# A change to a kernel

A Trainium2 kernel in raw Bass. Each change is traced through the code before it is run; then its result is given, and at the end why.

## The inputs

From the reference program:

~~~python
D_MODEL = 1024
BATCH = 1
SEQ = 256
DEPTH = 2
N_GROUPS = 4
GROUP_HEADS = 4
GROUP_WIDTH = D_MODEL // N_GROUPS
HEAD_DIM = GROUP_WIDTH // GROUP_HEADS
MIX_WIDTH = N_GROUPS * GROUP_WIDTH
CONV_WIDTH = 3
RWKV_DECAY_RANK = 64
RWKV_ICLR_RANK = 64
RWKV_GATE_RANK = 128
RWKV_GN_EPS = 64e-5
RET_CHUNK = 128
MLA_Q_RANK = 384
MLA_KV_RANK = 128
MLA_NOPE = 64
MLA_ROPE = 32
MLA_V = 64
ATTN_BLOCK = 128
D_FF = 2816
ROPE_BASE = 10000.0
NORM_EPS = 1e-6
MAX_POS_OFFSET = 4096
IN_SPLITS = (
    GROUP_WIDTH, GROUP_WIDTH, GROUP_WIDTH,
    GROUP_WIDTH, GROUP_WIDTH, GROUP_WIDTH,
    RWKV_DECAY_RANK, RWKV_DECAY_RANK,
    RWKV_ICLR_RANK, RWKV_ICLR_RANK,
    RWKV_GATE_RANK,
    GROUP_WIDTH, GROUP_WIDTH, GROUP_WIDTH, GROUP_WIDTH,
    MLA_Q_RANK, MLA_KV_RANK + MLA_ROPE,
)
IN_WIDTH = sum(IN_SPLITS)
N_MIXERS = 2
N_POOL_LAYERS = (DEPTH + 1) // 2
N_DN_LAYERS = DEPTH // 2
RMS_EPS = 1e-6
POOL_WINDOWS = (2, 4, 8, 16)
POOL_GROUPS = len(POOL_WINDOWS)
DN_CONV = 4
def setup_inputs(seed=0):
    out = dict(first_inputs(seed))
    for name, value in second_inputs(seed + 1).items():
        if name != "x":
            out[name + "_2"] = value
    return out
def setup_inputs(seed=0):
    import zlib
    import numpy as np
    out = dict(_drawn_inputs(seed))
    spreads = {}
    factors = {'rwkv_w2_f': 22.199,
     'rwkv_w2_b': 8.0,
     'rwkv_a2_b': 2.682,
     'rwkv_k_k': 87.629,
     'rwkv_lnx_b': 5.166,
     'ret_gn_g': 3.316,
     'mla_q_a_norm': 8.0,
     'mla_kv_a_norm': 4.969,
     'moe_router_b_2': 5.485,
     'rwkv_k_a': 2.718,
     'rwkv_lnx_g': 2.687}
    for name, (base, spread) in spreads.items():
        noise = np.random.default_rng([zlib.crc32(name.encode()), seed]).standard_normal(out[name].shape)
        drawn = base * np.exp(spread * noise) if base else spread * noise
        out[name] = __import__('jax').numpy.asarray(drawn.astype(out[name].dtype))
    for name, factor in factors.items():
        out[name] = (out[name] * factor).astype(out[name].dtype)
    return out
~~~

## The kernel

This version passes the check below. Parts that the changes do not touch are left out, as marked.

~~~python
from contextlib import ExitStack
import numpy as np
import concourse.bass as bass
from concourse import mybir
F32 = mybir.dt.float32
F32R = mybir.dt.float32r
BF16 = mybir.dt.bfloat16
I32 = mybir.dt.int32
U32 = mybir.dt.uint32
ALU = mybir.AluOpType
ACT = mybir.ActivationFunctionType
AX = mybir.AxisListType
# ... lines 13 to 18 left out
FF = 2816
EF = 3584
GW = 256
FG = FF // GW
EG = EF // GW
E = 8
IN_W = 3488
TILE = C * GW
RAW = 6
SPLIT = 3
# ... lines 29 to 69 left out
    for b in (1, 2, 4, 8, 16, 32):
        low.append((i[:, None] // (2 * b) == i[None, :] // (2 * b)) & ((i[:, None] // b) % 2 == 1)
                   & ((i[None, :] // b) % 2 == 0))
    j = np.arange(64)
    put("low64", np.tile(np.concatenate([m[:64, :64] for m in low], 1), (2, 1)))
    put("up64", np.tile(np.concatenate([m[:64, :64].T for m in low], 1), (2, 1)))
    put("strict_low64", np.tile(j[:, None] > j[None, :], (2, 1)))
    put("strict_up64", np.tile(j[:, None] < j[None, :], (2, 1)))
    put("incl_low64", np.tile(j[:, None] >= j[None, :], (2, 1)))
    put("incl_up64", np.tile(j[:, None] <= j[None, :], (2, 1)))
    put("incl_up", blk & (i[:, None] <= i[None, :]))
    r = np.zeros((P, P))
    for h in range(2):
        for j in range(32):
            r[h * 64 + 32 + j, h * 64 + j] = -1
            r[h * 64 + j, h * 64 + 32 + j] = 1
    put("rot64", r)
    r = np.zeros((96, 96))
    for j in range(16):
        r[64 + 16 + j, 64 + j] = -1
        r[64 + j, 64 + 16 + j] = 1
    put("rot96", r)
    put("reset", np.tile((np.arange(S) % 64 != 0)[None], (P, 1)))
    inv = np.zeros((P, 2), np.float32)
    inv[:, 0] = np.power(np.float32(10000.0), -(i % 32).astype(np.float32) / np.float32(32))
    inv[64:96, 1] = np.power(np.float32(10000.0), -((i[64:96] - 64) % 16).astype(np.float32) / np.float32(16))
    put("inv", inv)
    put("tri", i[:, None] < i[None, :])
    put("iota", np.tile(i[None], (P, 1)))
    sm = np.zeros((P, 16), np.float32)
    sm[:, SMALL["eps"]] = EPS
    sm[:, SMALL["gn_eps"]] = 64e-5
    sm[:, SMALL["half_pi"]] = np.pi / 2
    sm[:, SMALL["one"]] = 1.0
    put("small", sm)
    return c
def vectors(inputs):
    rows = [np.asarray(inputs[name])[l].reshape(n, P) for l in range(DEPTH) for name, n in LAYER_VECS]
    rows += [np.asarray(inputs[name]).reshape(n, P) for name, n in SECOND_VECS]
    return np.ascontiguousarray(np.concatenate(rows, 0).T)
def retention_decay():
    i = np.arange(S)
    g = np.log(1.0 - 2.0 ** (-5.0 - np.arange(4)))
    return np.exp(g[:, None, None] * np.abs(i[None, :, None] - i[None, None, :])).astype(np.float32)
BAND_W = S + P
def pool_bands():
    t = np.arange(S)
    bands = np.zeros((P, 4, BAND_W), np.float32)
    for g, width in enumerate((2, 4, 8, 16)):
        back = t[None, :] - t[:, None]
        m = np.where((back >= 0) & (back < width), 1.0 / np.minimum(t + 1, width)[None, :], 0.0) - np.eye(S)
        bands[:, g, 0:S] = m[0:P]
        bands[:, g, S:] = m[P:, P:]
    return bands
FLAGS = ["arrived", "consts", "x_in", "vecs", "x_part", "sq_part", "mean", "root", "y_part", "scaled", "transposed", "norm_hi", "row_made", "row_taken",
         "xt_ready", "pos_in", "angles", "decay_in", "grow_in", "x_out"]
LAYER_FLAGS = ["in_act", "in_dve", "ret_put", "mla_put", "k_copied", "ret_gated", "rk_vsb", "part_y", "part_added", "rot", "roped", "ret_scores", "ret_decayed", "ret_o", "ret_sq", "ret_ms", "ret_rt", "mla_w", "mla_sq",
               "mla_ms", "mla_rt", "mla_normed", "qkv", "qk_copied", "mla_rot", "mla_roped", "mla_scores", "mla_max",
               "mla_exp", "probs_normed", "probs_tr", "probs_t", "mla_o",
               "rk_w", "rk_tanh", "rk_logits", "rk_sig", "rk_kk2", "rk_knorm", "rk_cums", "rk_exps", "rk_var",
               "rk_std", "rk_kx", "rk_vps", "rk_ab", "rk_mLB", "rk_mtok", "rk_mMK", "rk_eLT", "rk_eLB", "rk_etok",
               "rk_eMK", "rk_X", "rk_Xsb", "rk_wu", "rk_wsb", "rk_usb", "rk_h", "rk_gp", "rk_gsb", "rk_s",
               "rk_ssb", "rk_prodd", "rk_bonus", "rk_y", "rk_dev", "rk_sqd", "rk_yn", "rk_yT"]
SOLVE_FLAGS = ["sol_T0", "sol_T1", "sol_TT0", "sol_TT1", "sol_y0", "sol_y1", "sol_ysb0", "sol_ysb1", "sol_z0", "sol_z1"]
SECOND_FLAGS = ["pooled", "pool_u0", "pool_u", "pool_m", "pool_hi", "pool_w", "pool_r", "x_final", "narrow_in", "narrow_hi", "narrow_lo", "narrow_sum", "narrow_row", "narrow_done", "dn_z0", "dn_z", "dn_sp", "dn_tap", "dn_gc", "dn_eg",
                "dn_tail", "dn_conv", "dn_silu", "dn_sq", "dn_ss", "dn_rt", "dn_gr", "dn_unit", "dn_turned",
                "dn_taken", "dn_diag", "dn_spread", "dn_gram", "dn_L", "dn_Lt", "dn_LTs", "dn_qks", "dn_qkt", "dn_qkTs",
                "dn_dec", "dn_exp", "dn_w", "dn_u", "dn_ws", "dn_us", "dn_a", "dn_as", "dn_r", "dn_rs", "dn_s",
                "dn_o", "dn_sqd", "dn_on", "dn_oT", "dn_om", "dn_om2", "dn_or", "dn_hi", "sel", "ranks", "top", "top_exp", "picked", "pick_turned", "gathered", "gather_hi",
                "bank_read", "y_made", "y_taken", "back"]
WORK = 10368
LAYER_PLAN = ['ffn1', 'mix_in', 'rwkv', 'out', 'ffn2']
APART = ("rwkv", "dn_in", "dn_core")
SECOND_PLAN = ['pool', 'ffn3', 'dn_in', 'dn_core', 'dn_out', 'route', 'moe', 'final2']
def build(nc, a, out):
    with ExitStack() as ctx:
        def sb(name, shape, dt=F32):
            return ctx.enter_context(nc.sbuf_tensor(name, shape, dt))
        def sem(name):
            return ctx.enter_context(nc.semaphore(name))
        con = sb("con", [P, NCONST])
        x = sb("x", [P, TT, D])
        vec = sb("vec", [P, DEPTH * NLV + NSV])
        raw = sb("raw", [P, RAW, TILE])
        whi = sb("whi", [P, SPLIT, TILE], F32R)
        wlo = sb("wlo", [P, SPLIT, TILE], F32R)
        xboth = sb("xboth", [P, C, 2, S], F32R)
        xhi, xlo = xboth[:, :, 0, :], xboth[:, :, 1, :]
        hhi = sb("hhi", [P, 2, 2, S], F32R)
        hlo = sb("hlo", [P, 2, 2, S], F32R)
        work = sb("work", [P, WORK])
        U = sb("U", [P, 32, S])
        rope = sb("rope", [P, 4, S])
        pos = sb("pos", [P, S], I32)
        turn = sb("turn", [P, TT, P])
        nar_row = sb("nar_row", [16, S])
        tiny = sb("tiny", [P, 128])
        dn_tiny = sb("dn_tiny", [P, 288])
        dn_rows = sb("dn_rows", [P, 16])
        nar = sb("nar", [P, C * 16])
        nar_hi = sb("nar_hi", [P, C * 16], F32R)
        nar_lo = sb("nar_lo", [P, C * 16], F32R)
        ids = sb("ids", [1, 16], I32)
        idx_u = sb("idx_u", [P, TT, E], U32)
        zero = sb("zero", [P, HALF], BF16)
        ps = ctx.enter_context(nc.psum_tensor("ps", [P, 8, HALF], F32))
        def const(name, lo=0, n=None, p=P):
            s, w = CONST[name]
            return con[0:p, s + lo:s + lo + (w if n is None else n)]
        def small(name, p=P):
            return const("small", SMALL[name], 1, p)
        sil = work[:, 0:2 * 512].rearrange("p (a b) -> p a b", a=2)
        hid = work[:, 1024:1536]
        xs = work[:, 1536:1536 + TT * D].rearrange("p (t d) -> p t d", t=TT)
        raw_landed = [sem(f"raw_landed{i}") for i in range(RAW)]
        raw_free = [sem(f"raw_free{i}") for i in range(RAW)]
        hi_ready = [sem(f"hi_ready{i}") for i in range(RAW)]
        far_landed = [sem(f"far_landed{i}") for i in range(FAR)]
        far_free = [sem(f"far_free{i}") for i in range(FAR)]
        split_ready = [sem(f"split_ready{i}") for i in range(SPLIT)]
# ... lines 190 to 203 left out
        staged = [sem(f"stage{i}") for i in range(max(len(LAYER_FLAGS), len(SECOND_FLAGS)))]
        for names in (LAYER_FLAGS, SECOND_FLAGS):
# ... lines 206 to 211 left out
        def take(eng, s, n=1):
            eng.wait_ge(s, n)
            eng.sem_clear(s)
# ... lines 215 to 222 left out
        def raw_slot(n):
            return raw[:, n % RAW, :], raw_landed[n % RAW], raw_free[n % RAW]
# ... lines 225 to 229 left out
        def load_apart(sp, n, src):
            take(sp, raw_free[n % RAW])
            dst = raw[:, n % RAW, :].rearrange("p (c a f) -> p c a f", c=C, a=2)
            for i in range(2):
                sp.dma_start(dst[:, :, i, :], src[:, :, 3 * i * P:(3 * i + 1) * P]).then_inc(raw_landed[n % RAW], 16)
        def cols(w, row0, col0, width=GW, blocks=C):
            return w[bass.ds(row0, blocks * P), bass.ds(col0, width)].rearrange("(c p) f -> p c f", p=P)
        def split_hi(act, n, width=TILE, landed=16, slot_of=raw_slot):
# ... lines 238 to 240 left out
            act.copy(whi[:, n % SPLIT, 0:width], buf[:, 0:width]).then_inc(hi_ready[n % RAW], 1)
        def split_lo(dve, n, width=TILE, slot_of=raw_slot):
            buf, _, free_ = slot_of(n)
            dve.tensor_tensor(wlo[:, n % SPLIT, 0:width], buf[:, 0:width], whi[:, n % SPLIT, 0:width],
                              ALU.subtract).then_inc(split_ready[n % SPLIT], 1)
# ... lines 246 to 304 left out
        def norm_vector(dve, gain, first):
            scale_vector(dve)
            for c in range(C):
# ... lines 308 to 310 left out
                dve.scalar_tensor_tensor(out=xlo[:, c, :], in0=turned_x(c, first), scalar=gain(c), in1=xhi[:, c, :],
                                         op0=ALU.mult, op1=ALU.subtract).then_inc(f["xt_ready"], 1)
# ... lines 313 to 345 left out
        def enter_vector(dve, gain, splits=None):
            for c in range(C):
# ... lines 348 to 352 left out
                dve.scalar_tensor_tensor(out=xlo[:, c, :], in0=turned_x(c, FFN_BANK), scalar=gain(c), in1=xhi[:, c, :],
                                         op0=ALU.mult, op1=ALU.subtract).then_inc(f["xt_ready"], 1)
# ... lines 355 to 423 left out
        def refill_vector(dve, n):
            take(dve, hi_ready[(n - 1 + SPLIT) % RAW])
            split_lo(dve, n - 1 + SPLIT)
        PASSES = ((whi, 0), (wlo, 0), (whi, 1))
        def take_split(pe, n):
            take(pe, split_ready[n % SPLIT])
        def wide_fresh(pe, n, first_bank):
            take_split(pe, n)
            wait_xt(pe, 0)
            for c in range(C):
                for b in range(2):
# ... lines 435 to 437 left out
                    pe.matmul(ps[:, first_bank + b, :], whi[:, n % SPLIT, at], xboth[:, c].rearrange("p a t -> p (a t)"),
                              start=(c == 0), stop=False, skip_group_check=True)
                    mm = pe.matmul(ps[:, first_bank + b, 0:S], wlo[:, n % SPLIT, at], xhi[:, c, :], start=False,
                                   stop=(c == C - 1), skip_group_check=True)
            return mm
        def wide(pe, n, first_bank):
            take_split(pe, n)
            for b in range(2):
                for c in range(C):
                    pe.matmul(ps[:, first_bank + b, :], whi[:, n % SPLIT, c * GW + b * P:c * GW + (b + 1) * P],
                              xboth[:, c].rearrange("p a t -> p (a t)"), start=(c == 0), stop=False, skip_group_check=True)
                for c in range(C):
                    mm = pe.matmul(ps[:, first_bank + b, 0:S], wlo[:, n % SPLIT, c * GW + b * P:c * GW + (b + 1) * P],
# ... lines 451 to 525 left out
        def ffn_vector(dve, n, groups):
            def add_hi(dst, first_bank):
                return dve.tensor_tensor(two(dst), two_parts(first_bank)[0], two(dst), ALU.add)
            def refill(m):
                take(dve, hi_ready[m % RAW])
# ... lines 531 to 541 left out
            def make_hidden(q):
# ... lines 543 to 546 left out
                dve.tensor_tensor(hlo[:, q], two(hid), hhi[:, q], ALU.subtract).then_inc(hid_ready[q], 1)
# ... lines 548 to 587 left out
        def start_vector(dve):
            for i in range(RAW):
                dve.sem_inc(raw_free[i], 1)
# ... lines 591 to 600 left out
        def first_splits_vector(dve):
            for i in range(SPLIT - 1):
                take(dve, hi_ready[i])
# ... lines 604 to 623 left out
        def rope_tables_pool(pool):
# ... lines 625 to 630 left out
            for k, shift in ((COS64, 0.25), (SIN64, 0.0), (COS96, 0.25), (SIN96, 0.0)):
# ... lines 632 to 638 left out
                pool.tensor_scalar(turns, turns, magic, None, ALU.subtract)
# ... lines 640 to 656 left out
        IN_TILES = -(-IN_W // GW)
# ... lines 658 to 691 left out
        def project_vector(dve, n, total, dst, rows=lambda j: slice(0, P), width=lambda j: TILE, ahead=lambda j: None):
            for j in range(-(-total // GW)):
                ahead(j)
                m = n + j
                take(dve, hi_ready[(m + SPLIT) % RAW])
                dve.tensor_copy(dst[rows(j), 2 * j + 1, :], ps[rows(j), 2 * (m % SPLIT) + 1, 0:S])
                split_lo(dve, m + SPLIT, width(j + SPLIT))
        def add_out(part, name, row0=lambda l: l * D, early=lambda act: None, mean_ahead=False, begin=lambda dve: None):
# ... lines 700 to 714 left out
            def vector(dve, n, l):
                begin(dve)
                for j in range(tiles - 1):
                    refill_vector(dve, n + j + 1)
# ... lines 719 to 722 left out
        def in_starts(j):
            return ((0, P), (P, P)) if j < IN_TILES - 1 else ((0, P), (64, 96))
        V_TILE, APART_TILE = 10, 9
        def in_width(p):
            return C * tile_width(IN_ORDER[p], IN_W) if p < IN_TILES else TILE
        def in_landed(p):
            return 32 if p < IN_TILES and IN_ORDER[p] == APART_TILE else 16
# ... lines 730 to 732 left out
        ret_sq = ret_tmp[:, 2:4, :]
        ret_rt = ret_tmp[:, 0:2, :]
        ret_g = U[:, U_RG:U_RG + 4:3, :]
        QD = 96
        mla_sq = work[:, 0:1024].rearrange("p (b t) -> p b t", b=4)
# ... lines 738 to 753 left out
        def put_part(dve, i, src):
            dve.tensor_copy(hhi[:, i], src)
            dve.drain()
            dve.tensor_tensor(hlo[:, i], src, hhi[:, i], ALU.subtract)
# ... lines 758 to 776 left out
        def mix_in_stream(sp, n, l):
# ... lines 778 to 784 left out
            return n + IN_TILES
        def mla_sums_tensor(pe):
            pe.wait_ge(f["mla_sq"], 1)
            for c in range(3):
                pe.matmul(half_of(3, 0), const("ones"), mla_sq[:, c, :], start=(c == 0), stop=(c == 2))
            pe.matmul(half_of(3, 1), const("ones"), mla_sq[:, 3, :], start=True, stop=True).then_inc(f["mla_ms"], 1)
        def mla_project_tensor(pe):
            pe.wait_ge(f["mla_w"], 32)
# ... lines 793 to 803 left out
        def mla_rot_tensor(pe):
            pe.wait_ge(f["qk_copied"], 1)
            pe.wait_ge(f["k_copied"], 1)
# ... lines 807 to 810 left out
        def ret_rot_tensor(pe):
            pe.wait_ge(f["in_act"], 6)
            pe.wait_ge(f["in_dve"], 5)
            for i in range(4):
                mm = pe.matmul(half_of(6 + i // 2, i % 2), const("rot64"), U[:, U_RQ + i, :], start=True, stop=True)
            mm.then_inc(f["rot"], 1)
        def mla_scores_tensor(pe):
            pe.wait_ge(f["mla_roped"], 1)
            for h in range(4):
                if h == 3:
                    pe.wait_ge(f["roped"], 1)
# ... lines 822 to 825 left out
        def ret_scores_tensor(pe):
            pe.wait_ge(f["roped"], 2)
            for h in range(4):
# ... lines 829 to 834 left out
                mm.then_inc(f["ret_scores"], 1)
        def ret_out_tensor(pe):
            for h in range(4):
                pe.wait_ge(f["ret_decayed"], h + 1)
# ... lines 839 to 841 left out
                if h % 2:
                    mm.then_inc(f["ret_o"], 1)
        def ret_sums_tensor(pe):
            pe.wait_ge(f["ret_sq"], 1)
            pe.wait_ge(f["mla_exp"], 4)
            for b in range(2):
                mm = pe.matmul(half_of(6, b), const("bdones"), ret_sq[:, b, :], start=True, stop=True)
            mm.then_inc(f["ret_ms"], 1)
        def mla_turn_tensor(pe):
            for h in range(4):
                pe.wait_ge(f["probs_normed"], h + 1)
                if h == 3:
                    pe.wait_ge(f["ret_rt"], 1)
# ... lines 855 to 867 left out
        def mix_in_tensor(pe, n, l):
# ... lines 869 to 890 left out
            return n + IN_TILES
        def mix_in_loads(act, l):
            act.dma_start(decay, a["decay"].rearrange("h (t p) i -> p h t i", p=P)).then_inc(f["decay_in"], 16)
            act.dma_start(mla_qb, flat2(a["mla_q_b"])[bass.ds(l * 384, 384), :]
                          .rearrange("(c p) n -> p c n", p=P)).then_inc(f["mla_w"], 16)
            act.dma_start(mla_kvb, flat2(a["mla_kv_b"])[bass.ds(l * P, P), :]).then_inc(f["mla_w"], 16)
        def mix_in_scalar(act, n, l):
# ... lines 898 to 902 left out
            for p, j in enumerate(IN_ORDER):
                if p == 3:
                    act.wait_ge(f["in_dve"], 2)
                    act.wait_ge(f["in_act"], 3)
                    act.activation(mla_sq, U[:, U_QA:U_QA + 4, :], ACT.Square).then_inc(f["mla_sq"], 1)
# ... lines 908 to 914 left out
                elif p == 6:
                    act.wait_ge(f["qkv"], 1)
                    act.copy(K[0:64, :, :], halves_of(5, 2, slice(0, 64))).then_inc(f["k_copied"], 1)
                elif p == 8:
                    act.wait_ge(f["in_dve"], 7)
                    act.activation(ret_g, ret_g, ACT.Silu).then_inc(f["ret_gated"], 1)
# ... lines 921 to 928 left out
                elif p == 11:
                    act.wait_ge(f["ret_o"], 2)
                    act.activation(ret_sq, halves_of(7, 1), ACT.Square).then_inc(f["ret_sq"], 1)
                    act.wait_ge(f["ret_ms"], 1)
                    act.activation(ret_rt, halves_of(6, 1), ACT.Sqrt, bias=small("eps"), scale=1.0 / 64) \
                       .then_inc(f["ret_rt"], 1)
# ... lines 935 to 939 left out
                elif p == 13:
                    act.wait_ge(f["rk_kk2"], 1)
                    act.activation(by_pair(rk_Kt[0]).rearrange("p b t -> p (b t)"), ps[:, 2, :], ACT.Sqrt).then_inc(f["rk_knorm"], 1)
                    act.wait_ge(f["in_act"], 12)
# ... lines 944 to 947 left out
                act.copy(U[:, 2 * j, :], half_of(m % SPLIT, 0)).then_inc(f["in_act"], 1)
                split_hi(act, m + SPLIT, in_width(p + SPLIT), in_landed(p + SPLIT))
            return n + IN_TILES
# ... lines 951 to 959 left out
        def mla_copy_vector(dve):
            dve.wait_ge(f["qkv"], 1)
            dve.wait_ge(f["in_dve"], 3)
# ... lines 963 to 980 left out
        def ret_rope_vector(dve):
            q = U[:, U_RQ:U_RQ + 4, :]
            dve.wait_ge(f["rot"], 1)
            dve.tensor_tensor(ret_tmp, halves_of(6, 2), bc(rope[:, SIN64, :], 4), ALU.mult).then_inc(f["roped"], 1)
            dve.tensor_tensor(q, q, bc(rope[:, COS64, :], 4), ALU.mult)
            dve.drain()
            dve.tensor_tensor(q, q, ret_tmp, ALU.add).then_inc(f["roped"], 1)
# ... lines 988 to 992 left out
        def ret_decay_vector(dve):
            dve.wait_ge(f["decay_in"], 16)
            for h in range(4):
                dve.wait_ge(f["ret_scores"], h + 1)
                dve.scalar_tensor_tensor(out=ret_s[:, h, :, :], in0=halves_of(RET_BANK[h], 1),
                                         scalar=64 ** -0.5, in1=decay[:, h, :, :], op0=ALU.mult,
                                         op1=ALU.mult).then_inc(f["ret_decayed"], 1)
# ... lines 1000 to 1008 left out
        def conv_vector(dve):
# ... lines 1010 to 1012 left out
            dve.wait_ge(f["in_act"], 10)
# ... lines 1014 to 1029 left out
        def ret_finish_vector(dve):
            o = ret_tmp[:, 2:4, :]
            dve.wait_ge(f["ret_rt"], 1)
            dve.wait_ge(f["ret_gated"], 1)
            dve.reciprocal(ret_rt, ret_rt)
            dve.drain()
            dve.tensor_tensor(ret_rt, ret_rt, ret_g, ALU.mult)
            dve.drain()
            for b in range(2):
                dve.scalar_tensor_tensor(out=o[:, b, :], in0=half_of(7, b), scalar=layer_vec("ret_gn_g")(b),
                                         in1=ret_rt[:, b, :], op0=ALU.mult, op1=ALU.mult)
            dve.drain()
            put_part(dve, 1, o)
            dve.drain().then_inc(f["ret_put"], 1)
        def mix_in_vector(dve, n, l):
            dve.wait_ge(consts_rest, 16)
            norm_vector(dve, layer_vec("mix_norm"), n % SPLIT)
            take(dve, hi_ready[(n - 1 + SPLIT) % RAW])
            split_lo(dve, n - 1 + SPLIT, in_width(SPLIT - 1))
            for p, j in enumerate(IN_ORDER):
# ... lines 1050 to 1070 left out
                rows = slice(0, P if j < IN_TILES - 1 else 96)
                take(dve, hi_ready[(m + SPLIT) % RAW])
                dve.tensor_copy(U[rows, 2 * j + 1, :], half_of(m % SPLIT, 1, rows)).then_inc(f["in_dve"], 1)
# ... lines 1074 to 1078 left out
            dve.tensor_tensor(xlo[:, 6:8, :], o, xhi[:, 6:8, :], ALU.subtract).then_inc(f["mla_put"], 1)
            return n + IN_TILES
# ... lines 1081 to 1186 left out
        def rk_scalar(act, n, l):
            act.wait_ge(f["ret_put"], 1)
# ... lines 1189 to 1228 left out
        def rk_build_tensor(pe, d):
# ... lines 1230 to 1234 left out
            else:
                pe.wait_ge(f["rk_vsb"], 1)
# ... lines 1237 to 1244 left out
            pe.wait_ge(f["part_added"], 2 * TT)
# ... lines 1246 to 1289 left out
        def rk_second_tensor(pe):
            pe.wait_ge(f["in_act"], 14)
            pe.wait_ge(f["in_dve"], 14)
# ... lines 1293 to 1300 left out
        def mix_out_tensor(pe, n, i):
            def opened(k):
                if i == 0 and k == 3:
                    rk_second_tensor(pe)
                    pe.wait_ge(f["mla_put"], 1)
            if i == 0:
                pe.wait_ge(f["ret_put"], 1)
            hp = ([[h[:, 0, b, :] for b in range(2)] for h in (hhi, hlo)], [[h[:, 1, b, :] for b in range(2)] for h in (hhi, hlo)],
                  [[h[:, 6 + b, :] for b in range(2)] for h in (xhi, xlo)])[i]
            down(pe, n + i, hp, TT, i == 2, OUT_BANKS, "part_y", i == 0, opened)
# ... lines 1311 to 1322 left out
        def rk_tensor(pe, n, l):
            pe.wait_ge(f["rk_w"], 80)
            pe.wait_ge(f["rk_tanh"], 1)
            pe.wait_ge(f["in_dve"], 13)
# ... lines 1327 to 1390 left out
        def rk_prep_vector(dve, d):
# ... lines 1392 to 1404 left out
            if d == 0:
                dve.tensor_tensor(exc, cum, sg, ALU.subtract)
                d_().then_inc(f["rk_cums"], 1)
            else:
                d_()
                dve.tensor_tensor(by_eight(ar[:, 0]), rk_tot[d].rearrange("p b c -> p (b c)").unsqueeze(2).to_broadcast([P, 8, CH]),
                                  by_eight(ar[:, 1]), ALU.subtract)
# ... lines 1412 to 1418 left out
                dve.tensor_copy(by_pair(rk_ksum), kd)
            else:
                dve.tensor_tensor(by_pair(rk_ksum), by_pair(rk_ksum), kd, ALU.add)
        def rk_scale_vector(dve, d):
            ar = rk_ar[d]
            dve.wait_ge(f["rk_exps"], d + 1)
            dve.tensor_tensor(by_pair(rk_B[d]), by_pair(rk_B[d]), by_pair(rk_ev[d]), ALU.mult)
            dve.scalar_tensor_tensor(out=by_eight(ar[:, 0]), in0=by_eight(rk_kk), scalar=-1.0, in1=by_eight(ar[:, 0]),
                                     op0=ALU.mult, op1=ALU.mult)
            dve.tensor_tensor(by_pair(ar[:, 1]), U[:, U_R:U_R + 2, :], by_pair(ar[:, 1]), ALU.mult)
            dve.tensor_tensor(by_pair(rk_K[d]), by_pair(rk_K[d]), by_pair(rk_ev[d]), ALU.mult).then_inc(f["rk_ab"], 1)
        def rk_evacuate_vector(dve, d):
            lo, up, strict, incl = MASKS[d]
            T, TT = by_eight(rk_T[d]), by_eight(rk_TT[d])
            dve.wait_ge(f["rk_mLB"], d + 1)
            dve.tensor_tensor(T, bank(0), mask64(lo), ALU.mult)
            dve.wait_ge(f["rk_eLT"], d + 1)
            dve.tensor_tensor(TT, banks_two(1, 0), mask64(up), ALU.mult)
            dve.tensor_tensor(by_eight(rk_btrb[d][:, 1]), banks_two(1, 1), mask64(incl), ALU.mult).then_inc(f["rk_eLB"], 1)
            dve.drain()
            dve.tensor_tensor(T, T, bc(eye64, 8), ALU.add).then_inc(f[f"sol_T{d}"], 1)
            dve.tensor_tensor(TT, TT, bc(eye64, 8), ALU.add).then_inc(f[f"sol_TT{d}"], 1)
            dve.wait_ge(f["rk_mMK"], d + 1)
            dve.tensor_tensor(by_eight(rk_MK[d]), banks_two(3, 0), mask64(strict), ALU.mult)
            dve.tensor_tensor(by_eight(rk_RK[d]), banks_two(3, 1), mask64(incl), ALU.mult).then_inc(f["rk_eMK"], 1)
        def rk_state_vector(dve, d, k):
            c = RANK[d][k]
            dve.wait_ge(f["rk_s"], 2 * (k - 1) + d + 1)
            for b in range(2):
                st = dve.scalar_tensor_tensor(out=rk_S[d][:, k - 1, b, :], in0=ps[:, H_BANK[d], (2 * (k - 1) + b) * 64:(2 * (k - 1) + b + 1) * 64],
                                              scalar=rk_tot[d][:, b, c:c + 1], in1=rk_H[d][:, b, c, :], op0=ALU.mult,
                                              op1=ALU.add)
            st.then_inc(f["rk_ssb"], 1)
        def part_add_vector(dve):
            for i, (t, s) in enumerate(PARTS):
                dve.wait_ge(f["part_y"], i + 1)
                dve.tensor_tensor(x_half(t, s), ps[:, OUT_BANKS[2 * t + s], :], x_half(t, s), ALU.add).then_inc(f["part_added"], 1)
        def rk_key_vector(dve):
            dve.wait_ge(f["in_act"], 11)
            dve.wait_ge(f["in_dve"], 11)
            for b in range(2):
                ka = layer_vec("rwkv_k_a")(b)
                dve.tensor_scalar(rk_omka[:, b:b + 1], ka, -1.0, 1.0, ALU.mult, ALU.add)
                dve.tensor_scalar(by_pair(rk_kk)[:, b, :], U[:, U_K + b, :], layer_vec("rwkv_k_k")(b), None, ALU.mult)
            dve.drain()
            dve.tensor_tensor(rk_ksum, rk_kk, rk_kk, ALU.mult).then_inc(f["rk_kx"], 1)
        def rk_unit_vector(dve):
            dve.wait_ge(f["rk_knorm"], 1)
            dve.tensor_scalar(rk_Kt[0], rk_Kt[0], 1e-12, None, ALU.max)
            dve.drain()
            dve.reciprocal(rk_Kt[0], rk_Kt[0])
            dve.drain()
            dve.tensor_tensor(rk_kk, rk_kk, rk_Kt[0], ALU.mult)
            dve.drain()
        def rk_vector(dve, n, l):
            d_ = dve.drain
            dve.wait_ge(f["in_act"], 14)
            rk_prep_vector(dve, 0)
            dve.wait_ge(f["rk_vps"], 1)
            dve.tensor_copy(by_eight(rk_V), bank(0)).then_inc(f["rk_vsb"], 1)
            rk_prep_vector(dve, 1)
            rk_scale_vector(dve, 0)
# ... lines 1481 to 1487 stand in the diff
                dve.wait_ge(f["rk_wu"], d + 1)
                for k, dst in enumerate((rk_W, rk_U0)):
                    st = dve.tensor_copy(dst[d][:, 0], bank_two(WU_BANK[d], k))
                st.then_inc(f["rk_wsb"], 1)
            for b in range(2):
                st = dve.scalar_tensor_tensor(out=by_pair(rk_prod)[:, b, :], in0=U[:, U_R + b, :],
                                              scalar=layer_vec("rwkv_r_k")(b), in1=by_pair(rk_ksum)[:, b, :],
                                              op0=ALU.mult, op1=ALU.mult)
            st.then_inc(f["rk_prodd"], 1)
            for d in range(2):
                dve.wait_ge(f["rk_h"], d + 1)
                dve.tensor_tensor(by_eight(rk_H[d]), bank(H_BANK[d]),
                                  rk_tot[d].rearrange("p b c -> p (b c)").unsqueeze(2).to_broadcast([P, 8, CH]), ALU.mult)
                dve.wait_ge(f["rk_gp"], d + 1)
                dve.tensor_tensor(by_eight(rk_GT[d]), banks_two(GP_BANK[d], 0), bc(eye64, 8), ALU.add)
                dve.tensor_tensor(by_eight(rk_PT[d]), banks_two(GP_BANK[d], 1), by_eight(rk_ar[d][:, 1]),
                                  ALU.add).then_inc(f["rk_gsb"], 1)
            d_()
            for d in range(2):
                rk_state_vector(dve, d, 1)
            refill_vector(dve, n + 3)
            for d in range(2):
                rk_state_vector(dve, d, 2)
            rk_finish_vector(dve)
            return n + 3
        def rk_bonus_vector(dve):
            dve.wait_ge(f["rk_bonus"], 1)
            dve.tensor_tensor(by_pair(rk_ksum), ps[:, 2, :].rearrange("p (b t) -> p b t", b=2), U[:, U_V:U_V + 2, :], ALU.mult)
            dve.drain()
# ... lines 1517 to 1522 stand in the diff
            return n + 3
        def out_stream(sp, n, l):
            load_tile(sp, n, cols(w["w_out"], l * D + 2 * P, 0, D, 2))
            return n + 1
        def out_tensor(pe, n, l):
            down(pe, n, [[h[:, 2 + b, :] for b in range(2)] for h in (xhi, xlo)], TT, True, fresh=True)
            return n + 1
        def out_vector(dve, n, l):
            add_y(dve, 1.0)
            return n + 1
        def rk_finish_vector(dve):
            d_ = dve.drain
            yv, sq = by_eight(rk_yv), by_eight(rk_sq)
            dve.wait_ge(f["rk_y"], 1)
            dve.tensor_reduce(tiny[:, 40:48], bank(0), AX.X, ALU.add)
            d_()
            dve.scalar_tensor_tensor(out=yv, in0=tiny[:, 40:48].unsqueeze(2).to_broadcast([P, 8, 64]), scalar=-1.0 / 64,
                                     in1=bank(0), op0=ALU.mult, op1=ALU.add).then_inc(f["rk_dev"], 1)
            dve.wait_ge(f["rk_sqd"], 1)
            dve.tensor_reduce(tiny[:, 48:56], sq, AX.X, ALU.add).then_inc(f["rk_var"], 1)
            dve.wait_ge(f["rk_std"], 1)
            dve.reciprocal(tiny[:, 64:72], tiny[:, 56:64])
            d_()
            dve.tensor_tensor(yv, yv, tiny[:, 64:72].unsqueeze(2).to_broadcast([P, 8, 64]), ALU.mult) \
               .then_inc(f["rk_yn"], 1)
            rk_bonus_vector(dve)
            dve.wait_ge(f["rk_yT"], 1)
            o = by_pair(rk_kk)
            for b in range(2):
                dve.scalar_tensor_tensor(out=o[:, b, :], in0=ps[:, 1, b * S:(b + 1) * S], scalar=layer_vec("rwkv_lnx_g")(b),
                                         in1=by_pair(rk_ksum)[:, b, :], op0=ALU.mult, op1=ALU.add)
            d_()
            dve.tensor_tensor(o, o, ps[:, 3, :].rearrange("p (b t) -> p b t", b=2), ALU.mult)
            d_()
            dve.tensor_copy(xhi[:, 2:4, :], o)
            d_()
            dve.tensor_tensor(xlo[:, 2:4, :], o, xhi[:, 2:4, :], ALU.subtract)
        pool_u = work[:, 0:1024].rearrange("p (q t f) -> p q t f", q=2, t=TT)
        pool_band = work[:, 2048:2048 + 4 * BAND_W].rearrange("p (g t) -> p g t", g=4)
        pool_row = work[:, 5120:6144]
        pool_final = work[:, 8192:8192 + D]
        pool_gain = tiny[:, 80:80 + C]
        pool_r = tiny[:, 88:88 + TT]
        POOL_TILES = D // GW
        POOL_M_BANK = (1, 3, 4, 6)
        def pool_bank(p, t):
            return 4 + 2 * (p % 2) + t
        def pool_parts(g):
            return (hhi[:, g], hlo[:, g]) if g < 2 else (xhi[:, 2 * g - 4:2 * g - 2], xlo[:, 2 * g - 4:2 * g - 2])
        def pool_m(g):
            return halves_of(POOL_M_BANK[g], 1)
        def pool_stream(sp, n, l):
            project_stream(sp, n, w["pool_w_in_2"], 0, D)
# ... lines 1576 to 1662 left out
        def pool_vector(dve, n, l):
            def lo(g):
                hi, lo_ = pool_parts(g)
                dve.wait_ge(f["pool_hi"], g + 1)
                dve.tensor_tensor(lo_, pool_m(g), hi, ALU.subtract).then_inc(f["pooled"], 1)
# ... lines 1668 to 1680 left out
            refill_vector(dve, n)
# ... lines 1682 to 1686 left out
            for p in range(POOL_TILES):
# ... lines 1688 to 1691 left out
                if p == 0:
                    group_w = raw[:, (n + POOL_TILES) % RAW, :].rearrange("p (g b e) -> p g b e", g=4, b=2)
                    dve.wait_ge(raw_landed[(n + POOL_TILES) % RAW], 16)
                    dve.tensor_tensor(group_w, group_w, pool_row.rearrange("p (g e) -> p g e", g=4).unsqueeze(2)
                                      .to_broadcast([P, 4, 2, GW]), ALU.mult).then_inc(f["pool_w"], 1)
                if p < POOL_TILES - 1:
                    refill_vector(dve, m + 1)
# ... lines 1699 to 1704 left out
            refill_vector(dve, n + POOL_TILES)
# ... lines 1706 to 1753 left out
        def narrow_vector(dve, cols_n):
            dve.wait_ge(f["narrow_hi"], 1)
            dve.tensor_tensor(nar_lo[:, 0:C * cols_n], nar[:, 0:C * cols_n], nar_hi[:, 0:C * cols_n],
                              ALU.subtract).then_inc(f["narrow_lo"], 1)
# ... lines 1758 to 1897 left out
        def dn_in_vector(dve, n, l):
# ... lines 1899 to 1901 left out
            refill_vector(dve, n)
            for j in range(DN_TILES):
# ... lines 1904 to 1917 left out
                elif j == 10:
                    dve.wait_ge(f["dn_eg"], 1)
                    dve.tensor_tensor(dn_tail, ps[:, 6, 16:32].rearrange("p (t h) -> p t h", t=TT), dn_gc,
                                      ALU.subtract).then_inc(f["dn_tail"], 1)
# ... lines 1922 to 1925 left out
                elif j == 12:
# ... lines 1927 to 1938 left out
                    for t in range(TT):
                        dve.tensor_tensor(dn_dec[t], per_token(dn_gc, t, m=64), bank(6 + t), ALU.subtract)
                        dve.tensor_tensor(dn_decT[t], bank(6 + t), per_token(dn_gc, t, m=64), ALU.subtract)
# ... lines 1942 to 1967 left out
                take(dve, hi_ready[(m + SPLIT) % RAW])
# ... lines 1969 to 2129 left out
        def dn_core_vector(dve):
# ... lines 2131 to 2187 left out
            for t in range(TT):
                tk = slice(t * P, (t + 1) * P)
                for q in range(2):
                    dve.wait_ge(f["dn_hi"], 2 * t + q + 1)
                    dve.tensor_tensor(xlo[:, 4 * q:4 * q + 4, tk], dn_out[:, 4 * q:4 * q + 4, tk],
                                      xhi[:, 4 * q:4 * q + 4, tk], ALU.subtract)
# ... lines 2194 to 2235 left out
        RING = RAW + FAR
        def moe_slots(n):
            def slot_of(m):
                s = (m - n) % RING
                if s < RAW:
                    return raw_slot(n + s)
                return far[s - RAW], far_landed[s - RAW], far_free[s - RAW]
# ... lines 2243 to 2276 left out
        def route_vector(dve, n, l):
# ... lines 2278 to 2300 left out
            dve.tensor_tensor(wts[:, :, 1:2], tops[:, :, 1:2], tops[:, :, 0:1], ALU.subtract)
# ... lines 2302 to 2351 left out
            refill_vector(dve, n)
# ... lines 2353 to 2399 left out
        def moe_tensor(pe, n, l):
            first_tiles = range(n, n + SPLIT)
            def upper(m):
                if m not in first_tiles:
                    pe.wait_ge(hi_ready[m % RAW], 1)
                else:
                    take_split(pe, m)
            def lower(m):
                if m not in first_tiles:
                    take_split(pe, m)
                    pe.sem_clear(hi_ready[m % RAW])
            def by_token(m, dst, q, part_ready=lambda k: None):
                for k in range(2):
                    part_ready(k)
                    upper(m + k)
                    for c in range(C // 2):
                        for part in (xhi, xlo):
                            pe.matmul(dst, part[:, k * C // 2 + c, xhalf(q)], whi[:, (m + k) % SPLIT, c * EW:(c + 1) * EW],
                                      start=(k == 0 and c == 0 and part is xhi), stop=False)
                    lower(m + k)
                    for c in range(C // 2):
                        mm = pe.matmul(dst, xhi[:, k * C // 2 + c, xhalf(q)], wlo[:, (m + k) % SPLIT, c * EW:(c + 1) * EW],
# ... lines 2422 to 2432 left out
            def downs(m, g, final=False):
                take(pe, hid_ready[0])
                for k in range(2):
# ... lines 2436 to 2438 left out
                    for s in range(2):
                        for b in range(2):
                            for part in (hh, hl):
                                pe.matmul(ps[:, s, :], part[:, g % 2, 2 * k + b, :], whi[:, (m + k) % SPLIT, cols_of(b, s)],
                                          start=False, stop=False, skip_group_check=True)
                    lower(m + k)
                    for s in range(2):
                        for b in range(2):
                            mm = pe.matmul(ps[:, s, :], hh[:, g % 2, 2 * k + b, :], wlo[:, (m + k) % SPLIT, cols_of(b, s)],
# ... lines 2448 to 2585 left out
        def moe_vector(dve, n, l):
            slot_of = moe_slots(n)
            def refill(m, end):
                if m < end:
                    dve.wait_ge(hi_ready[m % RAW], 1)
# ... lines 2591 to 2593 left out
            def turned(g):
                take(dve, hid_hi)
                dve.tensor_tensor(hl[:, g % 2], ps[:, 2, :].rearrange("p (k t) -> p k t", t=P), hh[:, g % 2],
                                  ALU.subtract).then_inc(hid_ready[0], 1)
# ... lines 2598 to 2604 left out
            def gather_lo(bank, b, q):
                return dve.tensor_tensor(xlo[:, 4 * b:4 * b + 4, xhalf(q)], four(bank), xhi[:, 4 * b:4 * b + 4, xhalf(q)],
                                         ALU.subtract)
# ... lines 2608 to 2661 left out
            lo.then_inc(f["xt_ready"], 1)
            open_end = n + 10 * ITEM_TILES
            for k in range(4):
                refill(n + SPLIT + k, open_end)
            make_hid(0)
            n += 4
            pairs = dve.value_load(ids[0:1, 12:13], min_val=E // 2 - 1, max_val=SLOTS // 2 - 1)
            with long_loop(dve, pairs) as j:
                for q in range(2):
                    between(item(n + q * ITEM_TILES, q, j * 2 + q, open_end), q, open_end)
            end = n + 2 * ITEM_TILES - 4
            between(item(n, 0, pairs * 2, end), 0, end)
            item(n + ITEM_TILES, 1, pairs * 2 + 1, end, True)
            turned(2 * EN - 1)
            refill(end - 1, end)
            for i, (t, s) in enumerate(PARTS):
                dve.wait_ge(f["back"], i + 1)
                if i == len(PARTS) - 1:
                    dve.sem_clear(f["back"])
                    mean_vector(dve, 0)
                add_back(4 + 2 * t + s, t, s).then_inc(f["x_part"], 1)
            return n
        def flat2(w):
            return w.rearrange("l r c -> (l r) c")
        w = {k: flat2(a[k]) for k in ("ffn1_w_gate", "ffn1_w_up", "ffn1_w_down", "ffn2_w_gate", "ffn2_w_up",
                                      "ffn2_w_down", "w_in", "w_out", "ffn_w_gate_2", "ffn_w_up_2",
                                      "ffn_w_down_2", "pool_w_in_2", "dn_w_in_2", "dn_w_out_2")}
        STREAM, TENSOR, VECTOR, SCALAR, POOL = {}, {}, {}, {}, {}
        def add_ffn(part, gain, names, scale, in_layers, order=PARTS, mean_ahead=False):
            def is_first(n, l):
                return part == "ffn1" and l == 0
            def stream(sp, n, l):
                row = l * D if in_layers else 0
                frow = l * FF if in_layers else 0
                ffn_stream(sp, n, *(w[k] for k in names), row, frow, FG)
                return n + 3 * FG
            def tensor(pe, n, l):
                enter_tensor(pe, order)
                ffn_tensor(pe, n, FG)
                return n + 3 * FG
            def vector(dve, n, l):
                enter_vector(dve, gain, first_splits_vector if is_first(n, l) else None)
                factor_vector(dve, scale)
                ffn_vector(dve, n, FG)
                add_y(dve, None, lambda: refill_vector(dve, n + 3 * FG - 1), mean_ahead)
                return n + 3 * FG
            def scalar(act, n, l):
                enter_scalar(act, gain, order, first_splits_scalar if is_first(n, l) else None)
                refill_scalar(act, n)
                ffn_scalar(act, n, FG)
                return n + 3 * FG
            STREAM[part], TENSOR[part], VECTOR[part], SCALAR[part] = stream, tensor, vector, scalar
        add_ffn("ffn1", layer_vec("ffn1_norm"), ("ffn1_w_gate", "ffn1_w_up", "ffn1_w_down"), 0.5, True, mean_ahead=True)
        add_ffn("ffn2", layer_vec("ffn2_norm"), ("ffn2_w_gate", "ffn2_w_up", "ffn2_w_down"), 0.5, True)
# ... lines 2716 to 2721 stand in the diff
                squares_scalar(act, moe_scratch)
                return n
            def tensor(pe, n, l):
                return n
            def vector(dve, n, l):
                for t in range(TT):
                    rstd_vector(dve, t)
                take(dve, f["grow_in"], 16)
                for t in range(TT):
                    for s in range(2):
                        if then == "x_part" and (t, s) == PARTS[-1]:
                            mean_vector(dve, 0)
                        dve.scalar_tensor_tensor(out=x_half(t, s), in0=x_half(t, s), scalar=tiny[:, 6 + t:7 + t],
                                                 in1=grow[:, s * HALF:(s + 1) * HALF], op0=ALU.mult,
                                                 op1=ALU.mult).then_inc(f[then], 1)
                return n
            STREAM[part], TENSOR[part], VECTOR[part], SCALAR[part] = same, tensor, vector, scalar
        add_final("final2", "x_out")
        STREAM["mix_in"], TENSOR["mix_in"], VECTOR["mix_in"], SCALAR["mix_in"] = (mix_in_stream, mix_in_tensor, mix_in_vector,
                                                                                  mix_in_scalar)
        STREAM["rwkv"], TENSOR["rwkv"], VECTOR["rwkv"], SCALAR["rwkv"] = rk_out_stream, rk_tensor, rk_vector, rk_scalar
        STREAM["out"], TENSOR["out"], VECTOR["out"] = out_stream, out_tensor, out_vector
        SCALAR["out"] = lambda act, n, l: n + 1
        def add_mix(part, tensor, vector, scalar, pool=None):
            def wrap(fn):
                def go_on(eng, n, l):
                    if fn is not None:
                        fn(eng, l) if fn.__code__.co_argcount == 2 else fn(eng)
                    return n
                return go_on
            STREAM[part] = lambda sp, n, l: n
            TENSOR[part], VECTOR[part], SCALAR[part], POOL[part] = wrap(tensor), wrap(vector), wrap(scalar), wrap(pool)
        STREAM["pool"], TENSOR["pool"], VECTOR["pool"], SCALAR["pool"] = pool_stream, pool_tensor, pool_vector, pool_scalar
        STREAM["dn_in"], TENSOR["dn_in"], VECTOR["dn_in"], SCALAR["dn_in"] = (dn_in_stream, dn_in_tensor, dn_in_vector,
                                                                              dn_in_scalar)
        add_mix("dn_core", dn_core_tensor, dn_core_vector, dn_core_scalar)
        add_out("dn_out", "dn_w_out_2", lambda l: 0, route_loads, True, open_far)
        STREAM["route"] = lambda sp, n, l: n
        TENSOR["route"], VECTOR["route"], SCALAR["route"] = route_tensor, route_vector, route_scalar
        STREAM["moe"], TENSOR["moe"], VECTOR["moe"], SCALAR["moe"] = moe_stream, moe_tensor, moe_vector, moe_scalar
        block = ctx.enter_context(nc.Block())
        @block.sync
        def _(sp):
            start_sync(sp)
            n = 0
            for l in range(DEPTH):
                now["layer"] = l
                for part in LAYER_PLAN:
                    n = STREAM[part](sp, n, l)
            for part in SECOND_PLAN:
                n = STREAM[part](sp, n, None)
            for t in range(TT):
                sp.wait_ge(f["x_out"], 2 * t + 2)
                sp.dma_start(out.rearrange("o (t p) d -> p (o t) d", p=P)[:, t, :], x[:, t, :]).then_inc(f["x_in"], 16)
# ... lines 2776 to 2799 left out
        def _(pool):
            pool.wait_ge(consts_rest, 16)
            pool.wait_ge(f["pos_in"], 16)
            for l in range(DEPTH):
                for part in LAYER_PLAN:
                    POOL.get(part, lambda *a: None)(pool, 0, l)
# ... lines 2806 to 2835 left out
~~~

## The check

Each version is built for the chip and then run in the instruction-level simulator with its race detector on. The run must end, and the outputs must be finite and agree with the reference within bounds. A version can fail by a data race, a semaphore race, a deadlock, NaN or inf, wrong values, a read of memory that it has not written, or a refusal by the build. The simulator fills memory that was never written with NaN and refuses most reads of bytes that still belong to an earlier tile. The race detector takes semaphore waits and drains, with what follows from them, as order. Queue order serves between TensorE's matmuls and transposes, except in the row-tile case below; on another engine it does not order a compute instruction's write after an earlier compute instruction's read, whatever the distance. It also counts as data races, when nothing orders them, two engines on one PSUM bank and 32-partition quadrant, reads included; two matmuls from different row tiles of one tiling mode into one bank and quadrant; and two Pool instructions in which different Q7 cores both read or both write the same 16 partitions, the cores being counted from each operand's start partition. A wait on an engine's compute instruction covers its earlier compute instructions. Most reads of SBUF or PSUM bytes last written under another tensor's name are refused, padding included.

## Change 1, to the kernel above

~~~diff
--- before.py
+++ after.py
@@ -1481,7 +1481,6 @@
             part_add_vector(dve)
             rk_scale_vector(dve, 1)
             for d in range(2):
-                refill_vector(dve, n + d + 1)
                 rk_evacuate_vector(dve, d)
             solve_vector(dve, eights(rk_T), eights(rk_TT), eights(rk_Y), (MASKS[0][0], MASKS[1][0]))
             for d in range(2):
@@ -1517,6 +1516,15 @@
             for b in range(2):
                 dve.tensor_scalar(by_pair(rk_ksum)[:, b, :], by_pair(rk_ksum)[:, b, :], layer_vec("rwkv_lnx_b")(b), None, ALU.add)
             dve.drain()
+        LAYER_TILES = 6 * FG + IN_TILES + 4
+        def rk_pool(pool, n, l):
+            n = l * LAYER_TILES + 3 * FG + IN_TILES
+            for d in range(2):
+                m = n + d + SPLIT
+                take(pool, hi_ready[m % RAW])
+                pool.tensor_tensor(wlo[:, m % SPLIT, :], raw[:, m % RAW, :], whi[:, m % SPLIT, :], ALU.subtract) \
+                    .then_inc(split_ready[m % SPLIT], 1)
+                pool.drain().then_inc(raw_free[m % RAW], 1)
         def rk_out_stream(sp, n, l):
             for i, j in enumerate((0, 2, 3)):
                 load_tile(sp, n + i, cols(w["w_out"], l * D + 2 * j * P, 0, D, 2))
@@ -2716,6 +2724,7 @@
         add_ffn("ffn3", second_vec("norm_ffn_g_2"), ("ffn_w_gate_2", "ffn_w_up_2", "ffn_w_down_2"), 1.0, False, BY_HALF, True)
         same = lambda eng, n, l: n
         POOL["ffn1"] = lambda pool, n, l: rope_tables_pool(pool)
+        POOL["rwkv"] = rk_pool
         def add_final(part, then):
             grow = final_row
             def scalar(act, n, l):
~~~

### Trace

1. The diff, in order.
 - `rk_vector` loses `refill_vector(dve, n + d + 1)` for d = 0, 1. Each was a take of `hi_ready[(n+d+SPLIT) % RAW]` plus a `split_lo` of tile n+d+3.
 - New `LAYER_TILES` and `rk_pool`: on Pool, take `hi_ready[m % RAW]`, subtract into `wlo[:, m % SPLIT]`, increment `split_ready`, then drain and increment `raw_free`.
 - `POOL["rwkv"] = rk_pool`.

2. Is the tile index right? Pool is called with n = 0, so `rk_pool` recomputes it. FG = 2816/256 = 11, and IN_TILES = ceil(3488/256) = 14. ffn1 uses 33 tiles, mix_in 14, rwkv 3, out 1 and ffn2 33, which sums to 84; 6*11+14+4 = 84. At l = 0, n = 33+14 = 47 and m = 50, 51. At l = 1, n = 131 and m = 134, 135. The removed calls split tiles n+3 and n+4, the same tiles, so the numbering is exact.

3. Are the operands legal on Pool? `raw`, `whi` and `wlo` are all SBUF, start at partition 0 and are TILE wide. No PSUM is touched, which matters because the Trainium skill's PSUM page bars GpSimd from it. Each Q7 core keeps its own 16 partitions in all three operands, so the core-split rule is not met.

4. Would the handoffs work if Pool ran at the right time? For tile 50 the chain would be ACT `split_hi` -> `hi_ready[2]` -> Pool clear, subtract -> `split_ready[2]` -> PE. The drain gives `raw_free[2]` -> SP load of tile 56 -> ACT. The clear precedes the drain on Pool's queue, so the next increment of `hi_ready[2]` would follow it. Within that premise the chain is complete.

5. Does anything hold Pool until tile 50? Its block reads `pool.wait_ge(consts_rest, 16)`, `pool.wait_ge(f["pos_in"], 16)`, then the plan. For l = 0: "ffn1" gives `rope_tables_pool`; "mix_in" has no printed Pool entry and falls to the `lambda *a: None`; "rwkv" gives `rk_pool`. The first instruction of `rk_pool` is `take(pool, hi_ready[50 % 6])`, that is `wait_ge(hi_ready[2], 1)` and a clear. No wait on a rwkv stage flag, `part_y` or `in_act` stands ahead of it in `rk_pool`.

6. What else raises `hi_ready[2]`? `split_hi` increments `hi_ready[n % RAW]` for every tile through the ring: 2, 8, 14, 20, 26, 32, 38, 44, then 50. The value 1 carries no tile number. DVE takes the same semaphore for each of those tiles: `refill_vector` and the ffn `refill` both run `take(dve, hi_ready[m % RAW])`. Previously only DVE took these slots in this part of the plan, in tile order. Now Pool, done with the rope tables, waits on the same semaphore while DVE is in ffn1 or mix_in.

7. A possible run: ACT splits tile 8 and `hi_ready[2]` becomes 1. Pool and DVE both wait for 1, and both clear. If Pool clears first, DVE may stay stuck on tile 8. If both pass, `wlo[:, 2]` is written twice: DVE's `split_lo` for tile 8 and Pool's subtract (8 % 3 = 2 and 50 % 3 = 2), with `split_ready[2]` and possibly `raw_free[2]` raised twice. Tile 9 with `hi_ready[3]`, `wlo[:, 0]` repeats this for m = 51.

8. Could the rope code hold Pool back? Part of `rope_tables_pool` is left out. It belongs to ffn1 of layer 0 and its tables feed mix_in's roping, which precedes tile 50. Needing rwkv's `part_y` before finishing would therefore stall mix_in. Even a late finish in mix_in leaves tiles such as 44 ahead of tile 50. The order is not supplied there.

9. Remaining places: the removed refills also took away DVE waits on ACT before `rk_evacuate_vector`. That function keeps `rk_mLB`, `rk_eLT` and `rk_mMK`; the buffer layout is left out, so aliasing is not judged. At l = 1 the take of `hi_ready[134 % 6 = 2]` has the same fault.

10. Weighing: the index arithmetic, operands and downstream chain hold. The fault is that a Pool wait meant for tile 50 can be met by increments for earlier tiles, with its clear unordered against DVE's waits and ACT's increments. A hang, or double writes of `wlo`, follow from it on some schedules, but the unordered wait and clear come first. The forecast is a semaphore race.

Verdict before the run: it fails with a semaphore race (chance of passing: 4 in 100).

### Result

The version failed with a semaphore race.

~~~text
SemaphoreRace: Pool (I-18224) waits for semaphore $114 hi_ready2 >= 1 but is not ordered after DVE (I-12773) (cleared it to 0), which can make it false again after Activation (I-15713) (incremented it to 1) met it: on hardware the wait may pass before that, after it, or never.
~~~

## Trying a fix

Steps 5 to 7 found it: Pool's wait for `hi_ready2` >= 1 (I-18224) is unordered after DVE's clear (I-12773) following Activation's increment (I-15713). Repair must start Pool after DVE's takes through tile 49; a DVE signal at the removed refills also keeps their `part_y` order.

~~~diff
--- before.py
+++ after.py
@@ -188,4 +188,5 @@
         far_free = [sem(f"far_free{i}") for i in range(FAR)]
         split_ready = [sem(f"split_ready{i}") for i in range(SPLIT)]
+        rk_turn = sem("rk_turn")
         tile_done = [sem(f"tile_done{i}") for i in range(SPLIT)]
         hid_ready = [sem(f"hid_ready{i}") for i in range(2)]
@@ -1480,4 +1481,5 @@
             rk_scale_vector(dve, 0)
             part_add_vector(dve)
+            dve.drain().then_inc(rk_turn, 1)
             rk_scale_vector(dve, 1)
             for d in range(2):
@@ -1520,4 +1522,5 @@
         def rk_pool(pool, n, l):
             n = l * LAYER_TILES + 3 * FG + IN_TILES
+            pool.wait_ge(rk_turn, l + 1)
             for d in range(2):
                 m = n + d + SPLIT
~~~

DVE's drain follows its clears for tiles 44 and 45, so Pool's waits come after them; layer 1 waits for count 2. `rk_turn` is never cleared, so it brings no new clear to order. DVE's take of tile 56 likely follows tile 53's split, hence PE's use of tile 50 and Pool's clear. Risks are one more semaphore and a DVE order on ACT that the removed refills supplied. A pass is likelier than not. Chance of passing: 74 in 100.

The patched version passed the check.

The pass confirms that waiting on `rk_turn` closes the reported race in both layers; the patched version was not run on a chip. It cures the fault and keeps both subtractions on Pool. Pool cannot start before `part_add_vector` ends, later than the clears alone require. "Must start Pool after DVE's takes through tile 49" asks too much: Pool waits only on `hi_ready[2]` and `hi_ready[3]`, whose last earlier takes are those of tiles 44 and 45. The signal is also not quite "at the removed refills": it stands before `rk_scale_vector(dve, 1)`, and they stood after it. The cause's "clear (I-12773) following" is too firm: the message says "can make it false again". "Likely follows tile 53's split" rests on left-out lines.

## Why change 1 failed

The rule that decides the case is the one behind the message: a wait for a count has to be ordered against every clear that could make the count false again once it has been met, either the wait after the clear or the clear after the wait. Here neither order holds. Before the change, DVE made all the takes of these slots in this part of the plan, so its own program order put each wait after its earlier clears.

A chip would be harmed too: by the code, Pool can consume an earlier tile's increment, leaving DVE stuck or `wlo` written twice. The Trainium skill's architecture overview says that engines run in parallel and synchronise only through semaphores.

The trace in hindsight. The forecast was right. Steps 5 and 6 decided it, and they hold. Step 8 leaned on the left-out body of `rope_tables_pool`; the result settles that doubt for the clear that the message names, since nothing there orders Pool after it. Step 7's hang and double write of `wlo` were not shown by a run. Step 9 left aliasing after the removed refills unjudged. The patched version also lacks those refills on DVE and passed, so the check found no such fault there, which settles nothing about a chip.

To carry over. When a take of a reused ring semaphore moves to another engine, check that a wait orders that engine after the former taker's earlier clears, and that the former taker's later waits are ordered after the new taker's clear, since a value of 1 does not say which tile raised it.
